# A change to a kernel

A Trainium2 kernel in raw Bass. Each change is traced through the code before it is run; then its result is given, and at the end why.

## The inputs

From the reference program:

~~~python
D_MODEL = 1024
BATCH = 1
SEQ = 256
DEPTH = 1
DEC_BATCH = 8
DEC_SEQ = 1
PAST_LEN = 2048
PAGE_SIZE = 128
SSD_HEADS = 16
SSD_HEADDIM = 64
SSD_D = SSD_HEADS * SSD_HEADDIM
SSD_GROUPS = 2
D_STATE = 128
CONV_W = 4
CONV_DIM = SSD_D + 2 * SSD_GROUPS * D_STATE
SSD_CHUNK = 64
HG_HEADS = 8
HG_DK = 128
HG_DV = 128
HG_D = HG_HEADS * HG_DV
HG_CHUNK = 32
D_MIX = SSD_D + HG_D
IN_SPLITS = (SSD_D, CONV_DIM, SSD_HEADS, HG_HEADS * HG_DK, HG_HEADS * HG_DK, HG_D, HG_D)
IN_COLS = sum(IN_SPLITS)
N_EGROUPS = 4
EXPERTS_PER_GROUP = 4
N_EXPERTS = N_EGROUPS * EXPERTS_PER_GROUP
EXPERT_FF = 512
TOP_K = 2
PLE_DIM = 256
EPS = 1e-6
kernel_name = 'hybrid_ssd_hgrn2_hmoe_decode_step'
~~~

The reference program's inputs, by name, type and shape:

~~~text
x_prompt: float32 [1, 256, 1024]
x_sample: float32 [8, 1, 1024]
state_ssm: float32 [1, 8, 16, 64, 128]
state_conv: float32 [1, 8, 3, 1536]
state_hgrn: float32 [1, 8, 8, 128, 128]
p_prompt: float32 [1, 1, 256, 256]
p_sample: float32 [1, 8, 1, 256]
norm_mix_w: float32 [1, 1024]
w_in: float32 [1, 1024, 6672]
conv_w: float32 [1, 4, 1536]
conv_b: float32 [1, 1536]
dt_bias: float32 [1, 16]
a_log: float32 [1, 16]
d_skip: float32 [1, 16]
ssd_norm_w: float32 [1, 1024]
lb_logits: float32 [2, 1024]
hg_norm_w: float32 [1, 1024]
w_out: float32 [1, 2048, 1024]
norm_ffn_w: float32 [1, 1024]
w_router_group: float32 [1, 1024, 4]
b_router_group: float32 [1, 4]
w_router_expert: float32 [1, 1024, 16]
b_router_expert: float32 [1, 4, 4]
w_exp_gate: float32 [1, 16, 1024, 512]
w_exp_up: float32 [1, 16, 1024, 512]
w_exp_down: float32 [1, 16, 512, 1024]
norm_ple_w: float32 [1, 1024]
w_ple_gate: float32 [1, 1024, 1024]
w_ple_proj: float32 [1, 256, 1024]
final_norm_w: float32 [1024]
~~~

## The kernel

This version passes the check below. Parts that the changes do not touch are left out, as marked.

~~~python
from contextlib import ExitStack
import concourse.bass as bass
import numpy as np
from concourse import mybir
ALU = mybir.AluOpType
ACT = mybir.ActivationFunctionType
AX = mybir.AxisListType
F32 = mybir.dt.float32
BF16 = mybir.dt.bfloat16
P = 128
D = 1024
NP_, NS = 256, 8
T = NP_ + NS
KT = D // P
# ... lines 15 to 52 left out
K_EPS = K_TOK + 3
# ... lines 54 to 82 left out
    def add(self, *name):
        self.at[name] = len(self.at)
# ... lines 85 to 108 left out
def make_jobs():
    a, v = JobList(), JobList()
    for ft in range(KT):
        a.add("xT", ft)
# ... lines 113 to 128 left out
    for tt in range(2):
        for half in range(2):
            v.add("xs", tt, half)
    for n in range(P_F - 4, P_V + 8):
        a.add("proj", n)
    for f in range(KT):
        v.add("y", f)
    for q in range(H // 4):
        for part in range(3):
            a.add("diff", q, part)
        if q == 2:
            for half in range(2):
                a.add("vs", half)
    for i in range(2):
        a.add("st", i)
    for tt in range(2):
        for half in range(2):
            a.add("vtok", tt, half)
    for h in range(HH):
        v.add("lv", h)
        v.add("off", h)
        if h:
            v.add("os", h - 1)
        if h == Y_NORM_AT:
            for g in range(G):
                a.add("yn", g)
        a.add("proj", P_Z + 2 * h)
        if h:
            for name in ("klt", "o", "sth"):
                a.add(name, h - 1)
        a.add("proj", P_Z + 2 * h + 1)
    for name in ("klt", "o", "sth"):
        a.add(name, HH - 1)
    v.add("os", HH - 1)
    v.add("ot")
    for h in range(HH):
        a.add("on", h)
    for c in range(KT):
        v.add("mix", c)
    a.add("norm", 1)
    v.add("rlog")
    v.add("rt")
    for tt in range(3):
        for half in range(2):
            a.add("ht", tt, half)
    v.add("cnt")
    v.add("idx")
    for i in range(2):
        v.add("tab", i)
    a.add("norm", 2)
# ... lines 179 to 187 stand in the diff
    ja, jv = make_jobs()
    ds = bass.ds
    def dram(name, shape):
        return nc.dram_tensor(name, shape, F32, kind="Internal").ap()
    bc_rows = dram("bc_rows", (NS, 2 * G * N))
    v_rows = dram("v_rows", (NS, HH * DV))
    h_rows = dram("h_rows", (T, D))
    pair_rows = dram("pair_rows", (TOP_K * T, D))
    h_halves = h_rows.rearrange("t (h c) -> (t h) c", h=2)
    pair_halves = pair_rows.rearrange("t (h c) -> (t h) c", h=2)
    w_in = ins["w_in"][0].rearrange("(k p) c -> p k c", p=P)
    w_out = ins["w_out"][0].rearrange("(k p) c -> p k c", p=P)
    w_pg = ins["w_ple_gate"][0].rearrange("(k p) c -> p k c", p=P)
    w_pp = ins["w_ple_proj"][0].rearrange("(k p) c -> p k c", p=P)
    ctx = ExitStack()
    with ctx:
        def sb(name, shape):
            return ctx.enter_context(nc.sbuf_tensor(name, shape, F32))
        def sem(name):
            return ctx.enter_context(nc.semaphore(name))
        K = sb("K", [P, K_N])
        ident = K[:, K_ID:K_ID + P]
        ones = K[:, K_ONES:K_ONES + P]
        eps = K[:, K_EPS:K_EPS + 1]
        xT = sb("xT", [P, KT, T])
        hT = sb("hT", [P, KT, T])
        sq = sb("sq", [P, KT, T])
        prm = sb("prm", [P, R_N + 8])
        rstd = sb("rstd", [P, 2, T])
        arena = sb("arena", [P, ARENA])
        used = [0]
        def carve(*shape, at=None):
            if at is not None:
                used[0] = at
            n = int(np.prod(shape))
            v = arena[:, used[0]:used[0] + n]
            used[0] += n
            assert used[0] <= ARENA, used[0]
            if len(shape) == 1:
                return v
            names = "abcd"[:len(shape)]
            return v.rearrange(f"p ({' '.join(names)}) -> p {' '.join(names)}",
                               **{c: s for c, s in zip(names, shape)})
        PR = carve(NPROJ, T)
        W = carve(2, 4096)
        smalls = carve(900)
        early = used[0]
# ... lines 235 to 335 left out
        sq_end = carve(KT, T)
# ... lines 337 to 377 left out
        chips = sb("chips", [P, 2])
# ... lines 379 to 384 left out
        bank = [ctx.enter_context(nc.psum_tensor(f"bank{i}", [P, 512], F32)) for i in range(8)]
        a_full, a_took = sem("a_full"), sem("a_took")
        v_full, v_took = sem("v_full"), sem("v_took")
# ... lines 388 to 395 left out
        sq_done, norm_done = sem("sq_done"), sem("norm_done")
        sq_sum, counting_ready, rv_ready = sem("sq_sum"), sem("counting_ready"), sem("rv_ready")
# ... lines 398 to 437 left out
        ld_pg, ld_pp, x_new = sem("ld_pg"), sem("ld_pp"), sem("x_new")
# ... lines 439 to 444 left out
        def _(eng):
# ... lines 446 to 451 left out
            for g, c in enumerate(starts):
# ... lines 453 to 455 left out
                if g >= 2:
                    eng.wait_ge(a_full, ja["proj", 4 * g - 5] + 1)
                eng.dma_start(W[:, g % 2].rearrange("p (k c) -> p k c", k=KT), w_in[:, :, c:c + 512]
                              ).then_inc(w_slot[g % 2], 16)
            def w_out_group(g):
                if g < 2:
                    eng.wait_ge(a_full, ja["proj", 4 * (11 + g) + 3] + 1)
                else:
                    eng.wait_ge(v_full, jv["mix", 2 * (g - 2) + 1] + 1)
# ... lines 465 to 501 left out
            eng.wait_ge(v_full, jv["os", HH - 1] + 1)
# ... lines 503 to 506 left out
            eng.wait_ge(v_full, jv["ot"] + 1)
# ... lines 508 to 514 left out
            eng.wait_ge(v_full, jv["mix", 5] + 1)
            load_up(2)
            load_down(3)
            eng.wait_ge(v_full, jv["mix", KT - 1] + 1)
# ... lines 519 to 580 left out
            for tt, (t0, n) in enumerate(TOK):
                if tt != 1:
                    eng.wait_ge(a_took, ja["out", tt, 1 if tt == 0 else 0] + 1)
                if tt:
                    eng.wait_ge(v_took, jv["out", tt, 1] + 1)
# ... lines 586 to 589 left out
        def _(eng):
# ... lines 591 to 597 left out
            eng.dma_start(rb[:, 0:4], ins["b_router_group"][0:1].to_broadcast([P, 4])).then_inc(ld_r, 16)
            eng.dma_start(rb[:, 4:20], ins["b_router_expert"][0:1].rearrange("o g e -> o (g e)").to_broadcast([P, E])
                          ).then_inc(ld_r, 16)
            eng.dma_start(outs[6][0, :, 0:2], ins["state_conv"][0, :, 1:3]).then_inc(store, 16)
            n_store = 1
            def s1_load(b):
                eng.dma_start(S1[:, b % 4], ins["state_ssm"][0, b].rearrange("h p n -> (h p) n")
                              .rearrange("(f q) n -> q f n", q=P)).then_inc(s1_in[b % 4], 16)
            def s1_store(b):
                eng.wait_ge(s1_new, KT * (b + 1))
                eng.dma_start(outs[5][0, b].rearrange("h p n -> (h p) n").rearrange("(f q) n -> q f n", q=P),
                              S1[:, b % 4]).then_inc(s1_out[b % 4], 16)
            def bc_load(b):
                eng.dma_start(BCb[b % 4], bc_rows[b:b + 1].to_broadcast([P, 2 * G * N])).then_inc(bcb_in[b % 4], 16)
            eng.wait_ge(w_slot[0], 16)
            for b in range(4):
                s1_load(b)
            eng.wait_ge(v_took, jv["bcs"] + 1)
            eng.dma_start(bc_rows, bcs[:, :]).then_inc(bcs_out, 16)
            eng.wait_ge(bcs_out, 16)
            for b in range(4):
                bc_load(b)
            eng.wait_ge(a_took, ja["tail", 2] + 1)
            eng.dma_start(outs[3][0, 0], tail[0:3]).then_inc(tail_out, 16)
            eng.dma_start(outs[6][0, :, 2], tail[3:11]).then_inc(tail_out, 16)
            for b in range(NS):
                if b + 4 < NS:
                    eng.wait_ge(s1_new, KT * (b + 1))
                    bc_load(b + 4)
                s1_store(b)
                if 1 <= b < NS - 3:
                    eng.wait_ge(s1_out[b - 1], 16)
                    s1_load(b + 3)
            def s2_load(b):
                eng.dma_start(S2[:, b % 2], ins["state_hgrn"][0, b].rearrange("h k v -> k h v")).then_inc(s2_in[b % 2], 16)
            def s2_store(b):
                eng.wait_ge(s2_new, HH * (b + 1))
                eng.dma_start(outs[7][0, b].rearrange("h k v -> k h v"), S2[:, b % 2]).then_inc(s2_out[b % 2], 16)
            def vb_load(b):
                eng.dma_start(vb[b % 2], v_rows[b:b + 1].to_broadcast([P, HH * DV])).then_inc(vb_in[b % 2], 16)
            fill = consts[:, K_N:K_N + ZEROS].rearrange("p (o t) -> p o t", o=1).to_broadcast([P, 8, ZEROS])
            eng.dma_start(pair_rows.rearrange("r d -> (r d)").rearrange("(p o t) -> p o t", p=P, o=8), fill
                          ).then_inc(zeroed, 16)
            for p in range(4):
                eng.wait_ge(s1_out[p], 16 * 2)
            for b in range(2):
                s2_load(b)
            eng.wait_ge(a_took, ja["vs", 1] + 1)
# ... lines 646 to 656 stand in the diff
                    vb_load(b + 2)
                    eng.wait_ge(v_full, jv["os", b] + 1)
                    eng.wait_ge(s2_out[b % 2], 16 * (b // 2 + 1))
                    s2_load(b + 2)
            eng.wait_ge(a_took, ja["sth", HH - 1] + 1)
            eng.dma_start(outs[4][0, 0].rearrange("h k v -> k h v"), stage_h).then_inc(store, 16)
            n_store += 1
            eng.wait_ge(store, 16 * n_store)
            eng.wait_ge(tail_out, 32)
            eng.wait_ge(st_out, 16)
            for p in range(2):
                eng.wait_ge(s2_out[p], 16 * 4)
            eng.memset(chips[:, 0:1], 0.0).then_inc(mixers_done, 1)
            eng.wait_ge(v_full, jv["mix", KT - 1] + 1)
            for p in range(2):
                eng.memset(xg[:, p], 0.0).then_inc(xg_clear, 1)
            def gather(m, t, base):
                p = t % 2
                if t >= 2:
                    eng.wait_ge(m.x_full, 2 * (t - 2) + 2)
                eng.indirect_dma_start(
                    out=o_xg[:, p], out_offset=None, in_=h_rows,
                    in_offset=bass.IndirectOffsetOnAxis(ap=row_of[:, 0, base + t:base + t + 1], axis=0),
                    bounds_check=T - 1, oob_is_err=False).then_inc(m.rows[p], 16)
            def scatter(m, t, base):
                p = t % 2
                eng.wait_ge(m.d_took, 2 * (t + 1))
                eng.indirect_dma_start(
                    out=pair_rows, out_offset=bass.IndirectOffsetOnAxis(ap=row_of[:, 1, base + t:base + t + 1], axis=0),
                    in_=o_ys[:, p], in_offset=None,
                    bounds_check=TOP_K * T - 1, oob_is_err=False).then_inc(m.sent[p], 16)
            def tokens(m, n, base):
                for t in range(n + 4):
                    if t < n:
                        gather(m, t, base)
                    if t >= 4:
                        scatter(m, t - 4, base)
            def gather_halves(t):
                p = t % 2
                if t >= 2:
                    eng.wait_ge(main.x_full, t - 1)
                at = row_of[:, 0, t:t + 1] if t else first_at[:, 0:1]
                eng.indirect_dma_start(
                    out=xg[:, p], out_offset=None, in_=h_halves,
                    in_offset=bass.IndirectOffsetOnAxis(ap=at, axis=0),
                    bounds_check=2 * T - 1, oob_is_err=False).then_inc(main.rows[p], 16)
            def scatter_halves(t):
                p = t % 2
                eng.wait_ge(main.d_took, t + 1)
                eng.indirect_dma_start(
                    out=pair_halves, out_offset=bass.IndirectOffsetOnAxis(ap=row_of[:, 1, t:t + 1], axis=0),
                    in_=ys[:, p], in_offset=None,
                    bounds_check=2 * TOP_K * T - 1, oob_is_err=False).then_inc(main.sent[p], 16)
            def move_tokens(first, stop):
                for t in range(first, stop):
                    if t == TAB0:
                        eng.wait_ge(tab_ready, 2)
                    if t < E:
                        gather_halves(t)
                    if t == 3:
                        eng.wait_ge(zeroed, 16)
                    if 3 <= t < SENT + 3:
                        scatter_halves(t - 3)
            eng.wait_ge(xg_clear, 2)
            eng.wait_ge(hrow_out, 48)
            eng.wait_ge(v_took, jv["idx"] + 1)
            gather_halves(0)
            eng.wait_ge(tab_ready, 1)
            move_tokens(1, CHECK + 3)
            crowded = eng.value_load(most[0:1, 0:1], min_val=0, max_val=T)
            with eng.If(crowded > CAP):
                eng.wait_ge(o_tab_took, 1)
                for p in range(2):
                    eng.wait_ge(main.sent[p], 16 * (CHECK // 2))
                tokens(over, 2 * E, E)
                for p in range(2):
                    eng.wait_ge(over.sent[p], 16 * E)
            move_tokens(CHECK + 3, SENT + 3)
            for p in range(2):
                eng.wait_ge(main.sent[p], 16 * ((SENT + 1 - p) // 2))
        @block.tensor
        def _(eng):
            mm = nc.tensor.matmul
            def bank_a(n):
                if not isinstance(n, int) or n >= 4:
                    eng.wait_ge(a_took, n - 3)
            def open_a(*name):
                n = ja[name]
                bank_a(n)
                return bank[n % 4]
            def open_v(*name):
                n = jv[name]
                if n >= 4:
                    eng.wait_ge(v_took, n - 3)
                return bank[4 + n % 4]
            def norm_sum(k, x):
                ps = open_a("norm", k)
                if k < 3:
                    eng.wait_ge(sq_sum, k * (KT - 1))
                    mm(ps[:, 0:T], ones, x, start=True, stop=True).then_inc(a_full, 1)
                    return
                eng.wait_ge(sq_sum, k * (KT - 1) - 1)
                mm(ps[:, 0:T], ones, x, start=True, stop=False)
                eng.wait_ge(sq_done, (k + 1) * KT)
                mm(ps[:, 0:T], ones, sq_end[:, KT - 1], start=False, stop=True).then_inc(a_full, 1)
            eng.wait_ge(ld_k, 16)
            eng.wait_ge(ld_mix, 16)
            nc.tensor.transpose(open_v("mixw")[:, 0:KT], mrow[0:KT], ident[0:KT, 0:KT]).then_inc(v_full, 1)
            for ft in range(KT):
                ps = open_a("xT", ft)
                for i, (t0, n) in enumerate(TOK):
                    if ft == 0:
                        eng.wait_ge(ld_x[i], 16)
                    last = nc.tensor.transpose(ps[:, t0:t0 + n], xtok[0:n, i, ft * P:(ft + 1) * P], ident[0:n, 0:n])
                last.then_inc(a_full, 1)
            def proj_tile(slot, j, first, n_bank, group=None):
                w = W[:, slot].rearrange("p (k c) -> p k c", k=KT)
                bank_a(first + j)
                ps = bank[(n_bank + j) % 4]
                for k in range(KT):
                    if group == 0 and j == 0:
                        eng.wait_ge(raw_ready, k + 1)
                    if group == 1 and j == 0:
                        eng.wait_ge(norm_done, k + 1)
                    x = RAW[:, k] if group == 0 else hT[:, k]
                    last = mm(ps[:, 0:T], w[:, k, j * P:(j + 1) * P], x, start=(k == 0), stop=(k == KT - 1))
                last.then_inc(a_full, 1)
            def proj_group(g):
                eng.wait_ge(w_slot[g % 2], 16 * (g // 2 + 1))
                for j in range(4):
                    n = ja["proj", 4 * g]
                    proj_tile(g % 2, j, n, n, g)
                    if g == 0 and j == 0:
                        eng.wait_ge(ld_prm, 16 * 8)
                        nc.tensor.transpose(open_v("prm")[:, 0:R_N], prow[0:R_N], ident[0:R_N, 0:R_N]).then_inc(v_full, 1)
                    if g == 0 and j == 1:
                        ps = open_v("norm", 0)
                        eng.wait_ge(first_sum, KT - 1)
                        mm(ps[:, 0:T], ones, sq[:, 0], start=True, stop=True).then_inc(v_full, 1)
            proj_group(0)
            eng.wait_ge(drow_ready, 1)
            nc.tensor.transpose(open_v("prmD")[:, 0:KT], drow[0:KT], ident[0:KT, 0:KT]).then_inc(v_full, 1)
            ps = open_v("cst")
            eng.wait_ge(ld_p, 32)
            for c in range(CT):
                last = nc.tensor.transpose(ps[:, 24 * c:24 * c + 24], crow[0:24, c * P:(c + 1) * P], ident[0:24, 0:24])
            last.then_inc(v_full, 1)
            for g in range(1, 3):
                proj_group(g)
            eng.wait_ge(ld_s, 48)
            ps = open_v("dt")
            for i, (t0, n) in enumerate(TOK):
                for k in range(KT):
                    last = mm(ps[0:n, H * i:H * i + H], hT[:, k, t0:t0 + n], wdt[:, k], start=(k == 0), stop=(k == KT - 1))
            last.then_inc(v_full, 1)
            proj_group(3)
            eng.wait_ge(silu_done, CT)
            ps = open_v("bcs")
            for j in range(4):
                last = nc.tensor.transpose(ps[0:NS, j * P:(j + 1) * P], CV[:, KT + j, NP_:T], ident)
            last.then_inc(v_full, 1)
            for g in range(G):
                ps = open_v("cb", g)
                mm(ps[:, 0:NP_], CV[:, KT + g, 0:P], CV[:, KT + G + g, 0:NP_], start=True, stop=True)
                mm(ps[:, NP_:384], CV[:, KT + g, P:NP_], CV[:, KT + G + g, P:NP_], start=True, stop=True
                   ).then_inc(v_full, 1)
            eng.wait_ge(dtx_ready, 2)
            ps = open_v("dts")
# ... lines 825 to 828 left out
            last.then_inc(v_full, 1)
            ps = open_a("btok")
# ... lines 831 to 834 left out
            last.then_inc(a_full, 1)
            ps = open_a("w")
# ... lines 837 to 840 left out
            mm(ps[:, 0:H], ones, av[:, 1], start=False, stop=True)
            mm(ps[:, H:2 * H], after, av[:, 1], start=True, stop=True)
            mm(ps[:, 2 * H:3 * H], after, av[:, 0], start=True, stop=True).then_inc(a_full, 1)
            for i in range(3):
                ps = open_a("tail", i)
                for j in range(4):
                    last = nc.tensor.transpose(ps[0:11, j * P:(j + 1) * P], PR[:, 4 * i + j, NP_ - 3:T], ident)
                last.then_inc(a_full, 1)
            for tt in range(2):
                for half in range(2):
                    ps = open_v("xs", tt, half)
# ... lines 852 to 854 left out
                    last.then_inc(v_full, 1)
# ... lines 856 to 862 left out
            def diff(q):
                heads = slice(4 * q, 4 * q + 4)
                eng.wait_ge(am_ready, 2)
                for part, (w, tile) in enumerate(((after, 0), (after, 1), (ones, 1))):
                    ps = open_a("diff", q, part)
                    mm(ps[:, :].rearrange("p (h l) -> p h l", h=4), w, AM[:, tile, heads], start=True, stop=True
                       ).then_inc(a_full, 1)
            def y_pair(f):
                ps = open_v("y", f)
# ... lines 872 to 878 left out
                last.then_inc(v_full, 1)
            def sample_values():
                for half in range(2):
                    ps = open_a("vs", half)
                    for j in range(4):
                        last = nc.tensor.transpose(ps[0:NS, j * P:(j + 1) * P], PR[:, P_V + 4 * half + j, NP_:T], ident)
                    last.then_inc(a_full, 1)
# ... lines 886 to 893 left out
            for i in range(2):
                ps = open_a("st", i)
# ... lines 896 to 900 left out
                last.then_inc(a_full, 1)
            for tt in range(2):
                for half in range(2):
                    ps = open_a("vtok", tt, half)
# ... lines 905 to 907 left out
                    last.then_inc(a_full, 1)
            for f in range(KT - 2, KT):
                y_pair(f)
            def levels(h):
                qk, hl = QK[h // 2 % 2], h % 2
                eng.wait_ge(qk_ready, 16 * (h // 2 + 1))
                ps = open_v("lv", h)
# ... lines 915 to 928 left out
                last.then_inc(v_full, 1)
                ps = open_v("off", h)
# ... lines 931 to 934 left out
                last.then_inc(v_full, 1)
            def decode_out(b):
                ps = open_v("os", b)
# ... lines 938 to 944 left out
                last.then_inc(v_full, 1)
            def decode_turn():
                ps = open_v("ot")
                eng.wait_ge(v_took, jv["os", HH - 1] + 1)
                for half in range(2):
                    last = nc.tensor.transpose(ps[:, DV * half:DV * half + DV], orow[:, DV * half:DV * half + DV], ident)
                last.then_inc(v_full, 1)
            def head_out(h):
                hl = h % 2
                hc = slice(h * P, (h + 1) * P)
                ps = open_a("klt", h)
# ... lines 956 to 958 left out
                last.then_inc(a_full, 1)
                ps = open_a("o", h)
                eng.wait_ge(v_took, jv["off", h] + 1)
                eng.wait_ge(at_moved, 2 * h + 2)
                mm(ps[:, 0:NP_], vtok[:, 0, hc], AT[:, hl, 0:NP_], start=True, stop=False, skip_group_check=True)
                mm(ps[:, P:NP_], vtok[:, 1, hc], AT[:, hl, NP_:384], start=False, stop=True, skip_group_check=True
                   ).then_inc(a_full, 1)
                ps = open_a("sth", h)
# ... lines 967 to 969 left out
                last.then_inc(a_full, 1)
            for h in range(HH):
# ... lines 972 to 974 left out
                if h == Y_NORM_AT:
                    for g in range(G):
                        ps = open_a("yn", g)
                        eng.wait_ge(sq_m, 1)
                        for j in range(4):
                            last = mm(ps[:, 0:T], ones, ysq[:, 4 * g + j], start=(j == 0), stop=(j == 3))
                        last.then_inc(a_full, 1)
# ... lines 982 to 992 left out
            def mix(c, ks):
                g = c // 2
                s = (13 + g) % 2
                if 0 in ks:
# ... lines 997 to 999 left out
                    ps = open_v("mix", c)
                ps = bank[4 + jv["mix", c] % 4]
# ... lines 1002 to 1007 left out
                if 15 in ks:
                    last.then_inc(v_full, 1)
# ... lines 1010 to 1013 left out
            for h in range(HH):
                ps = open_a("on", h)
                eng.wait_ge(sq_m, 2 + h // 4)
                mm(ps[:, 0:T], ones, osq[:, h], start=True, stop=True).then_inc(a_full, 1)
# ... lines 1018 to 1021 left out
            def router_part(k):
                ps = open_v("rlog") if k == 0 else bank[4 + jv["rlog"] % 4]
                eng.wait_ge(norm_done, KT + k + 1)
                last = mm(ps[0:20, 0:T], wr[:, k], hT[:, k], start=(k == 0), stop=(k == KT - 1))
                if k == KT - 1:
                    last.then_inc(v_full, 1)
            def turn_factors(ps, col):
                for i, (t0, n) in enumerate(TOK):
                    last = nc.tensor.transpose(ps[0:n, col + i:col + i + 1], rstd[0:1, 1, t0:t0 + n], ident[0:1, 0:1])
                return last
# ... lines 1032 to 1039 left out
            norm_sum(1, sq[:, 0])
            def h_row(i, half):
                t0, n = TOK[i]
                ps = open_a("ht", i, half)
                for j in range(4):
                    last = nc.tensor.transpose(ps[0:n, j * P:(j + 1) * P], hT[:, 4 * half + j, t0:t0 + n], ident)
                last.then_inc(a_full, 1)
            for half in range(2):
                h_row(0, half)
            ps = open_v("rt")
            eng.wait_ge(v_took, jv["rlog"] + 1)
# ... lines 1051 to 1053 left out
            turn_factors(ps, 60).then_inc(v_full, 1)
# ... lines 1055 to 1062 left out
            ps = open_v("cnt")
# ... lines 1064 to 1068 left out
            last.then_inc(v_full, 1)
            halves = [slice(CAP * c, CAP * c + CAP) for c in range(2)]
            ps = open_v("idx")
# ... lines 1072 to 1077 left out
            last.then_inc(v_full, 1)
            def table(name, first, turns):
                ps = open_v("tab", name)
# ... lines 1081 to 1086 left out
                last.then_inc(v_full, 1)
# ... lines 1088 to 1093 left out
            keep_busy(bank[4 + jv["tab", 0] % 4], 3)
# ... lines 1095 to 1197 left out
            def halves_act(t):
# ... lines 1199 to 1202 left out
                else:
                    eng.wait_ge(v_took, jv["tab", 1] + 1)
# ... lines 1205 to 1258 left out
                eng.wait_ge(acc_ready, 3)
                for ft in range(KT):
                    ps = open_sum(first + ft)
                    for i, (t0, n) in enumerate(TOK):
                        last = nc.tensor.transpose(ps[:, t0:t0 + n], pairs[0:n, i, 0, ft * P:(ft + 1) * P], ident[0:n, 0:n])
                    last.then_inc(sum_full, 1)
            eng.wait_ge(a_took, ja["ht", 2, 1] + 1)
            halves_rows(0)
            def turns(first, stop):
                for t in range(first, stop):
                    halves_gate_up(t)
                    if t == 0:
                        table(1, TAB0, E)
                    halves_rows(t + 1)
                    if t > first:
                        halves_down(t - 1)
                    halves_act(t)
                    if 1 <= t <= PLE_JOBS:
                        ple_job(t - 1)
                if stop == E - 1:
                    add_late()
                halves_down(stop - 1)
            turns(0, CHECK)
            eng.wait_ge(ple_took, PLE_JOBS)
            eng.wait_ge(tab_ready, 1)
            crowded = eng.value_load(most[0:1, 0:1], min_val=0, max_val=T)
            with eng.If(crowded > CAP):
                eng.wait_ge(main.d_took, CHECK)
                eng.wait_ge(main.t_took, CHECK)
                over_table(bank[4])
                eng.wait_ge(o_tab_took, 1)
                experts(over, 2 * E)
            turns(CHECK, E - 1)
            halves_gate_up(E - 1)
            add_pairs(KT)
            halves_act(E - 1)
            halves_down(E - 1)
            add_last(2 * KT)
            eng.wait_ge(sum_took, 3 * KT - 3)
            eng.wait_ge(ld_pg, 32)
            for c in range(KT):
                w = WP[:, c // 4].rearrange("p (k c) -> p k c", k=KT)
                ps = open_v("pg", c)
                for k in range(KT):
                    if c == 0:
                        eng.wait_ge(norm_done, 2 * KT + k + 1)
                    last = mm(ps[:, 0:T], w[:, k, (c % 4) * P:(c % 4 + 1) * P], hT[:, k], start=(k == 0), stop=(k == KT - 1))
                last.then_inc(v_full, 1)
# ... lines 1307 to 1327 stand in the diff
            activation = nc.scalar.activation
            def full(*name):
                n = ja[name]
                eng.wait_ge(a_full, n + 1)
                return bank[n % 4]
            eng.dma_start(mrow[0:KT], ins["norm_mix_w"][0].rearrange("(c p) -> c p", p=P)).then_inc(ld_mix, 16)
            for r, name, rows in ((R_CW, "conv_w", 48), (R_CB, "conv_b", 12), (R_SN, "ssd_norm_w", 8),
                                  (R_HN, "hg_norm_w", 8), (R_FFN, "norm_ffn_w", 8),
                                  (R_PLE, "norm_ple_w", 8)):
                src = ins[name][0]
                src = (src.rearrange("k (c p) -> (k c) p", p=P) if name == "conv_w"
                       else src.rearrange("(c p) -> c p", p=P))
                eng.dma_start(prow[r:r + rows], src).then_inc(ld_prm, 16)
            eng.dma_start(prow[R_FIN:R_FIN + 8], ins["final_norm_w"].rearrange("(c p) -> c p", p=P)).then_inc(ld_prm, 16)
            eng.dma_start(prow[R_LB:R_LB + 16], ins["lb_logits"].rearrange("r (c p) -> (r c) p", p=P)).then_inc(ld_prm, 16)
            eng.wait_ge(table_in, 1)
            activation(chips[:, 1:2], chips[:, 1:2], ACT.Sqrt)
            def root(k):
                activation(rstd[:, 1], full("norm", k)[:, 0:T], ACT.Sqrt, scale=1.0 / D, bias=eps).then_inc(a_took, 1)
            def square(c, sem_, count, to=sq):
                eng.wait_ge(sem_, count)
                activation(to[:, c], xT[:, c], ACT.Square).then_inc(sq_done, 1)
            for ft in range(KT):
                activation(xT[:, ft], full("xT", ft)[:, 0:T], ACT.Copy).then_inc(a_took, 1)
            for ft in range(KT):
                square(ft, a_took, ft + 1)
            eng.wait_ge(ld_kr, 16)
            eng.wait_ge(v_full, jv["norm", 0] + 1)
            eng.wait_ge(v_took, jv["prm"] + 1)
            activation(rstd[:, 1], bank[4 + jv["norm", 0] % 4][:, 0:T], ACT.Sqrt, scale=1.0 / D, bias=eps).then_inc(v_took, 1)
            eng.wait_ge(lb_in, 2)
            activation(lbt, lbt, ACT.Exp).then_inc(lb_exp, 1)
            eng.wait_ge(ld_s, 48)
            activation(aneg, alog, ACT.Exp).then_inc(lb_exp, 1)
            def proj(n, func=ACT.Copy):
                activation(PR[:, n], full("proj", n)[:, 0:T], func).then_inc(a_took, 1)
            def conv_silu(c):
                eng.wait_ge(conv_done, c + 1)
                activation(CV[:, c], CV[:, c], ACT.Silu).then_inc(silu_done, 1)
            for n in range(CT):
                if n >= 4:
                    eng.wait_ge(a_took, ja["proj", 3] + 1)
                    proj(n)
                if n >= 2:
                    conv_silu(n - 2)
            for c in (CT - 2, CT - 1):
                conv_silu(c)
            eng.wait_ge(sp, 1)
# ... lines 1376 to 1391 left out
            eng.wait_ge(v_full, jv["dts"] + 1)
# ... lines 1393 to 1412 left out
            for q in range(H // 4):
                if q == 1:
                    eng.wait_ge(tail_out, 32)
                if q >= 2:
                    eng.wait_ge(v_full, jv["y", 2 * (q - 2) + 1] + 1)
# ... lines 1418 to 1433 left out
            eng.wait_ge(v_full, jv["y", KT - 1] + 1)
# ... lines 1435 to 1444 left out
            def head_take(h):
# ... lines 1446 to 1450 left out
                if h == 0:
                    eng.wait_ge(v_took, jv["y", KT - 1] + 1)
# ... lines 1453 to 1456 left out
            for h in range(HH):
                if h == Y_NORM_AT:
                    eng.wait_ge(y_raw, 1)
                    activation(ysq, PR[:, 0:KT], ACT.Square).then_inc(sq_m, 1)
                    for g in range(G):
                        activation(rstd[:, g], full("yn", g)[:, 0:T], ACT.Ln, scale=1.0 / (SD // G), bias=eps
# ... lines 1463 to 1472 left out
            eng.wait_ge(v_took, jv["ot"] + 1)
# ... lines 1474 to 1476 left out
            for h in range(HH):
                activation(ms[:, h], full("on", h)[:, 0:T], ACT.Ln, scale=1.0 / DV, bias=eps).then_inc(a_took, 1)
# ... lines 1479 to 1481 left out
            for c in range(KT):
                square(c, v_took, jv["mix", c] + 1)
# ... lines 1484 to 1512 left out
                silu(m, n - 1, 1)
                turned_act(m, n - 1, 1)
            def halves_turned(t):
                p = t % 2
                eng.wait_ge(main.x_full, t + 1)
                activation(xgT[:, p].rearrange("p k c -> p (k c)"), bank[2 + p][:, :], ACT.Copy).then_inc(main.x_took, 1)
            def halves_silu(t):
                p = t % 2
                eng.wait_ge(main.gu_full, t + 1)
                if t >= 2:
                    eng.wait_ge(main.mul_done, t - 1)
                activation(sil[:, p], bank[p][:, 0:FF // 2], ACT.Silu).then_inc(main.silu_done, 1)
            def halves_turned_act(t):
                p = t % 2
                eng.wait_ge(main.t_full, t + 1)
                activation(actT[:, p].rearrange("p k c -> p (k c)"), bank[5][:, 0:2 * P], ACT.Copy
                           ).then_inc(main.t_took, 1)
            def ple_take(n):
                eng.wait_ge(ple_full, n + 1)
                activation(pT[:, n] if n < 2 else ple_in[n - 2], bank[4][:, 0:T], ACT.Copy).then_inc(ple_took, 1)
            eng.wait_ge(rtok_ready, 2)
            for i, (t0, n) in enumerate(TOK):
                for half in range(2):
                    activation(htok[0:n, i].rearrange("p (h q j) -> p q h j", h=2, j=4)[:, 64 * half:64 * half + 64],
                               full("ht", i, half)[0:n, :].rearrange("p (q h j) -> p q h j", h=2, j=4),
                               ACT.Copy, scale=rtok[0:n, 0, i:i + 1]).then_inc(a_took, 1)
                eng.wait_ge(a_took, ja["ht", i, 1] + 1)
                eng.dma_start(h_rows[t0:t0 + n], htok[0:n, i]).then_inc(hrow_out, 16)
            eng.wait_ge(r_in, 1)
            activation(rs[:, 1], rs[:, 0], ACT.Exp).then_inc(r_exp, 1)
            eng.wait_ge(r_in, 2)
            activation(rs[:, 9], rs[:, 8], ACT.Exp).then_inc(r_exp, 1)
            halves_turned(0)
            for t in range(E):
                if t == CHECK:
                    eng.wait_ge(tab_ready, 1)
                    crowded = eng.value_load(most[0:1, 0:1], min_val=0, max_val=T)
                    with eng.If(crowded > CAP):
                        experts(over, 2 * E)
                halves_silu(t)
                if t + 1 < E:
                    halves_turned(t + 1)
                halves_turned_act(t)
                if 1 <= t <= PLE_JOBS:
                    ple_take(t - 1)
            for n in range(KT):
                square(n, sum_took, 2 * KT + n + 1, sq_end)
            root(2)
# ... lines 1561 to 1569 stand in the diff
            for i in (0, 2):
                t0, n = TOK[i]
                for half in range(2 if i == 0 else 1):
                    activation(ostage[0:n, i, 512 * half:512 * half + 512], full("out", i, half)[0:n, :],
                               ACT.Copy, scale=rtok[0:n, 1, i:i + 1]).then_inc(a_took, 1)
        @block.vector
        def _(eng):
            own = {dve: 0, o_dve: 0}
            def link(ins_, chain=dve):
                own[chain] += 1
                ins_.then_inc(chain, 1)
                eng.wait_ge(chain, own[chain])
            def full(*name):
                n = jv[name]
                eng.wait_ge(v_full, n + 1)
                return bank[4 + n % 4]
            def took(*name):
                eng.wait_ge(v_took, jv[name] + 1)
            def tt(out, a, b, op=ALU.mult):
                return nc.vector.tensor_tensor(out, a, b, op)
            def ts(out, a, s1, op0, s2=None, op1=None):
                if op1 is None:
                    return nc.vector.tensor_scalar(out, a, s1, None, op0)
                return nc.vector.tensor_scalar(out, a, s1, s2, op0, op1)
            def stt(out, a, s, b, op0, op1):
                return nc.vector.scalar_tensor_tensor(out, a, s, b, op0, op1)
            def col(r):
                return prm[:, r:r + 1]
            def spread(x, n):
                rows = x.shape[0]
                return x.rearrange("p (h o) -> p h o", o=1).to_broadcast([rows, x.shape[1], n])
            def weighted(c, job, row):
                took(job, c)
                ts(hT[:, c], xT[:, c], col(row + c), ALU.mult).then_inc(norm_done, 1)
            def token_factors(k, ps):
                nc.vector.reciprocal(rtok[0:NS, k, 2:3], ps[0:NS, 2:3]).then_inc(rtok_ready, 1)
                return nc.vector.reciprocal(rtok[:, k, 0:2], ps[:, 0:2])
            nc.vector.memset(chips[:, 1:2], 1.0).then_inc(table_in, 1)
            nc.vector.tensor_copy(mixw, full("mixw")[:, 0:KT]).then_inc(v_took, 1)
            took("mixw")
            for ft in range(KT):
                eng.wait_ge(a_took, ja["xT", ft] + 1)
                ts(RAW[:, ft], xT[:, ft], mixw[:, ft:ft + 1], ALU.mult).then_inc(raw_ready, 1)
            for ft in range(1, KT):
                eng.wait_ge(sq_done, ft + 1)
                if ft > 1:
                    eng.wait_ge(first_sum, ft - 1)
# ... lines 1617 to 1621 left out
            def first_take(n):
                eng.wait_ge(a_full, ja["proj", n] + 1)
# ... lines 1624 to 1736 left out
            def tree(pair, first=0, stop=8):
# ... lines 1738 to 1742 left out
                if pair >= 2 and first == 0:
                    eng.wait_ge(v_full, jv["off", 2 * pair - 3] + 1)
# ... lines 1745 to 1764 left out
                if stop == 8:
                    if pair >= 2:
                        eng.wait_ge(a_full, ja["klt", 2 * pair - 3] + 1)
# ... lines 1768 to 1787 left out
            eng.wait_ge(a_full, ja["st", 1] + 1)
# ... lines 1789 to 1837 left out
            for h in range(HH):
                mask(h)
                if h >= 2:
                    eng.wait_ge(a_full, ja["o", h - 2] + 1)
# ... lines 1842 to 1888 left out
            def add_square(n, k=1, x=sq, tiles=range(KT)):
                eng.wait_ge(sq_done, k * KT + n + 1)
# ... lines 1891 to 1893 left out
            for c in range(KT):
                tt(xT[:, c], xT[:, c], full("mix", c)[:, 0:T], ALU.add).then_inc(v_took, 1)
# ... lines 1896 to 2073 left out
            def sum_add(n, ft):
# ... lines 2075 to 2077 left out
                tt(xT[:, ft], xT[:, ft], SUM_BANK[n % 4][:, 0:T], ALU.add).then_inc(sum_took, 1)
            def weigh(n):
                eng.wait_ge(sum_took, 2 * KT + n + 1)
                ts(hT[:, n], xT[:, n], col(R_PLE + n), ALU.mult).then_inc(norm_done, 1)
# ... lines 2082 to 2084 left out
            took("tab", 1)
            row_numbers(E - TAB0, TAB0, dve).then_inc(tab_ready, 1)
            eng.wait_ge(tab_ready, 2)
            for t in range(1, CHECK):
                halves_mul(t)
                halves_result(t - 1)
            halves_result(CHECK - 1)
            eng.wait_ge(tab_ready, 1)
            crowded = eng.value_load(most[0:1, 0:1], min_val=0, max_val=T)
            with eng.If(crowded > CAP):
                over_one_hots()
                eng.wait_ge(o_tab, 1)
                link(tables(bank[4], 2 * E, E), o_dve)
                row_numbers(2 * E, E, o_dve).then_inc(o_tab_took, 1)
                eng.wait_ge(o_tab_took, 1)
                for p in range(2):
                    eng.wait_ge(main.sent[p], 16 * (CHECK // 2))
                experts(over, 2 * E, E)
            eng.wait_ge(ple_full, PLE_JOBS)
            late_rows()
            halves_mul(CHECK)
            for t in range(CHECK + 1, E - 1):
                halves_mul(t)
                halves_result(t - 1)
            for n in range(KT):
                sum_add(n, LATE_ORDER[n])
            last_result(E - 2)
            eng.wait_ge(pair_in, 64)
            for i in range(3):
                n = TOK[i][1]
                tt(pairs[0:n, i, 0], pairs[0:n, i, 0], pairs[0:n, i, 1], ALU.add).then_inc(acc_ready, 1)
            halves_mul(E - 1)
            for ft in range(KT):
                sum_add(KT + ft, ft)
            last_result(E - 1)
            for n in range(KT):
                sum_add(2 * KT + n, n)
                if n:
                    weigh(n - 1)
            weigh(KT - 1)
            for c in range(1, KT):
                add_square(c, 2, sq_end)
            eng.wait_ge(a_took, ja["norm", 2] + 1)
            link(nc.vector.reciprocal(rstd[:, 0], rstd[:, 1]))
            def gate_in(c):
                tt(gs[:, c % 2], full("pg", c)[:, 0:T], rstd[:, 0]).then_inc(v_took, 1)
            def add_ple(c):
                eng.wait_ge(gs_out, c + 1)
# ... lines 2133 to 2138 stand in the diff
                if c >= 2:
                    add_square(c - 1, 3, sq_end)
                add_ple(c)
            token_factors(1, full("sd")).then_inc(v_took, 1)
            took("sd")
            for half in range(2):
                ts(ostage[:, 1, 512 * half:512 * half + 512], full("out", 1, half)[:, :], rtok[:, 1, 1:2], ALU.mult
                   ).then_inc(v_took, 1)
            eng.wait_ge(rtok_ready, 3)
            ts(ostage[0:NS, 2, 512:1024], full("out", 2, 1)[0:NS, :], rtok[0:NS, 1, 2:3], ALU.mult).then_inc(v_took, 1)
_INS = ["x_prompt", "x_sample", "state_ssm", "state_conv", "state_hgrn", "p_prompt", "p_sample", "norm_mix_w",
        "w_in", "conv_w", "conv_b", "dt_bias", "a_log", "d_skip", "ssd_norm_w", "lb_logits", "hg_norm_w",
        "w_out", "norm_ffn_w", "w_router_group", "b_router_group", "w_router_expert", "b_router_expert",
        "w_exp_gate", "w_exp_up", "w_exp_down", "norm_ple_w", "w_ple_gate", "w_ple_proj", "final_norm_w"]
_OUTS = [(1, NP_, D), (NS, 1, D), (1, 1, H, HD, N), (1, 1, 3, CONV), (1, 1, HH, DK, DV),
         (1, NS, H, HD, N), (1, NS, 3, CONV), (1, NS, HH, DK, DV)]
def kernel(**inputs):
    import concourse.bacc as bacc
    from concourse.bass_utils import run_bass_kernel_spmd
    nc = bacc.Bacc("TRN2", target_bir_lowering=False, num_devices=1, dynamic_dma_scratch_size=SCRATCH)
    arrays, ins = {}, {}
    for name in _INS:
        x = np.ascontiguousarray(inputs[name])
        arrays[f"in_{name}"] = x
        ins[name] = nc.dram_tensor(f"in_{name}", x.shape, mybir.dt.from_np(x.dtype), kind="ExternalInput").ap()
    arrays["constants"] = constants()
    consts = nc.dram_tensor("constants", (P, K_N + ZEROS), F32, kind="ExternalInput").ap()
    outs = [nc.dram_tensor(f"out_{i}", shape, F32, kind="ExternalOutput").ap() for i, shape in enumerate(_OUTS)]
    build(nc, ins, outs, consts)
    r = run_bass_kernel_spmd(nc, [arrays], core_ids=[0])
    return tuple(r.results[0][f"out_{i}"] for i in range(len(_OUTS)))
~~~

## The check

Each version is built for the chip and then run in the instruction-level simulator with its race detector on. The run must end, and the outputs must be finite and agree with the reference within bounds. A version can fail by a data race, a semaphore race, a deadlock, NaN or inf, wrong values, a read of memory that it has not written, or a refusal by the build. The simulator fills memory that was never written with NaN and refuses most reads of bytes that still belong to an earlier tile.

## Change 1, to the kernel above

~~~diff
--- before.py
+++ after.py
@@ -179,9 +179,10 @@
     for c in range(KT):
         v.add("pg", c)
     a.add("norm", 3)
-    v.add("sd")
-    for tt in range(3):
-        for half in range(2):
+    for half in range(2):
+        if half:
+            v.add("sd")
+        for tt in range(3):
             (v if tt == 1 or (tt == 2 and half) else a).add("out", tt, half)
     return a, v
 def build(nc, ins, outs, consts):
@@ -646,11 +647,11 @@
             eng.dma_start(v_rows, vss).then_inc(vs_out, 16)
             eng.wait_ge(vs_out, 16)
             vb_load(0)
-            eng.wait_ge(v_took, jv["y", KT - 1] + 1)
-            vb_load(1)
             eng.wait_ge(a_took, ja["st", 1] + 1)
             eng.dma_start(outs[2][0, 0].rearrange("h p n -> (h p) n").rearrange("(f q) n -> q f n", q=P),
                           stage).then_inc(st_out, 16)
+            eng.wait_ge(v_took, jv["y", KT - 1] + 1)
+            vb_load(1)
             for b in range(NS):
                 s2_store(b)
                 if b + 2 < NS:
@@ -1307,21 +1308,21 @@
                 if c == 1:
                     eng.wait_ge(sum_took, 3 * KT)
                     norm_sum(2, sq_end[:, 0])
-            norm_sum(3, sq_end[:, 0])
             def out_row(ps, i, half):
                 t0, n = TOK[i]
                 eng.wait_ge(norm_done, 3 * KT + 4 * half + 4)
                 for j in range(4):
                     last = nc.tensor.transpose(ps[0:n, j * P:(j + 1) * P], fT[:, 4 * half + j, t0:t0 + n], ident)
                 return last
-            for half in range(2):
-                out_row(open_a("out", 0, half), 0, half).then_inc(a_full, 1)
+            out_row(open_a("out", 0, 0), 0, 0).then_inc(a_full, 1)
+            out_row(open_v("out", 1, 0), 1, 0).then_inc(v_full, 1)
+            out_row(open_a("out", 2, 0), 2, 0).then_inc(a_full, 1)
+            norm_sum(3, sq_end[:, 0])
             ps = open_v("sd")
             eng.wait_ge(a_took, ja["norm", 3] + 1)
             turn_factors(ps, 0).then_inc(v_full, 1)
-            for half in range(2):
-                out_row(open_v("out", 1, half), 1, half).then_inc(v_full, 1)
-            out_row(open_a("out", 2, 0), 2, 0).then_inc(a_full, 1)
+            out_row(open_a("out", 0, 1), 0, 1).then_inc(a_full, 1)
+            out_row(open_v("out", 1, 1), 1, 1).then_inc(v_full, 1)
             out_row(open_v("out", 2, 1), 2, 1).then_inc(v_full, 1)
         @block.scalar
         def _(eng):
@@ -1561,9 +1562,9 @@
             for c in range(KT):
                 eng.wait_ge(v_took, jv["pg", c] + 1)
                 activation(gs[:, c % 2], gs[:, c % 2], ACT.Sigmoid).then_inc(gs_out, 1)
-                if c == KT - 1:
-                    activation(chips[:, 1:2], eps, ACT.Sqrt)
-                square(c, x_new, c + 1, sq_end)
+                if c < KT - 1:
+                    square(c, x_new, c + 1, sq_end)
+            activation(chips[:, 1:2], eps, ACT.Sqrt)
             root(3)
             eng.wait_ge(rtok_ready, 3)
             eng.wait_ge(v_took, jv["sd"] + 1)
@@ -2133,6 +2134,8 @@
                 link(tt(gs[:, c % 2], gs[:, c % 2], ple_in[c]))
                 tt(xT[:, c], xT[:, c], gs[:, c % 2], ALU.add).then_inc(x_new, 1)
                 eng.wait_ge(x_new, c + 1)
+                if c == KT - 1:
+                    tt(sq_end[:, c], xT[:, c], xT[:, c]).then_inc(sq_done, 1)
                 ts(fT[:, c], xT[:, c], col(R_FIN + c), ALU.mult).then_inc(norm_done, 1)
             for c in range(KT):
                 gate_in(c)
~~~

### Trace

1. The hunks in order.
- make_jobs: the tail of the `v` list becomes pg 0–7, out(1,0), sd, out(1,1), out(2,1). The tail of the `a` list becomes norm 3, out(0,0), out(2,0), out(0,1). It sets bank numbers and the thresholds on `a_full`, `a_took`, `v_full`, `v_took`.
- GpSimd queue: the `stage` store moves ahead of the wait on y and `vb_load(1)`.
- TensorE tail: out(0,0), out(1,0), out(2,0) are issued before `norm_sum(3, ...)`; then sd, out(0,1), out(1,1), out(2,1).
- ScalarE: the square of c = 7 is dropped; the dummy `Sqrt` moves after the loop, before `root(3)`.
- VectorE: `add_ple(7)` writes `sq_end[:, 7]` and increments `sq_done`.

2. GpSimd hunk. Does the earlier wait create a cycle? `eng.wait_ge(a_took, ja["st", 1] + 1)` needs TensorE's st jobs, which are issued before `for f in range(KT - 2, KT): y_pair(f)`, and a ScalarE take whose lines are left out. `vb_load(1)` keeps its own wait on y and still precedes the `for b in range(NS)` loop, so the values of `vb_in[1]` keep their order. Printed lines show no harm here.

3. The square of c = 7. Old writer: ScalarE, after `x_new` 8. New writer: VectorE, after `eng.wait_ge(x_new, c + 1)` with c = 7, so `xT[:, 7]` has completed. The operands are three fp32 SBUF tiles in a `tensor_tensor`, an ordinary VectorE form. The earlier user of `sq_end[:, 7]` is `add_square(7, 2, sq_end)` on VectorE; `eng.wait_ge(a_took, ja["norm", 2] + 1)` stands between, reached through the `sq_sum` wait of `norm_sum(2)`. That closes the overwrite.

4. Counts on `sq_done`. The third round starts at 24. ScalarE squares 0–6 bring it to 31, and VectorE's increment to 32. `add_square(6, 3)` waits for 3·8 + 6 + 1 = 31, and it precedes `add_ple(7)` on VectorE, so the VectorE increment comes after all seven ScalarE ones. No wait can be met by a mixture. `norm_sum(3)` waits `sq_sum` 3·7 − 1 = 20, given by 7 + 7 + 6, and then `sq_done` 32. The sums agree.

5. Banks of the `a` tail. Let N be the index of norm 3; norm 2 is N − 1, and out(0,0), out(2,0), out(0,1) are N+1, N+2, N+3. `bank_a` waits `a_took` N − 2 for out(0,0), N − 1 for out(2,0), N − 3 for norm 3, N for out(0,1). The last needs root(2) only, so none of these waits hangs. The four jobs have four different banks.

6. Does the count on `a_full` still name its job? TensorE now completes out(0,0) first, taking `a_full` from N to N+1, then out(2,0) to N+2, then norm 3 to N+3. ScalarE executes `activation(rstd[:, 1], full("norm", k)[:, 0:T], ACT.Sqrt, ...)`, and `full` does `eng.wait_ge(a_full, n + 1)` with n = N. The threshold N+1 is therefore met by out(0,0), before norm 3 has completed. The job number and the issue order disagree.

7. Can something else hold `root(3)` back until norm 3 is done? out(0,0) waits `norm_done` 3·8 + 4 = 28, so it can run once fT 0–3 are written. ScalarE reaches `root(3)` after sigmoid 7, square 6 and the dummy `Sqrt`. Sigmoid 7 waits only for pg 7's `v_took`; square 6 waits `x_new` 7. On VectorE, `add_ple(7)` waits `gs_out` 8, the increment of sigmoid 7, and only then performs the linked multiply, the add to `xT`, and the new square. norm 3's closing matmul waits `sq_done` 32, from that square. Previously ScalarE's own square 7 and the properly numbered `a_full` stood in the way; both are gone.

8. Hence the ScalarE read of `bank[N % 4]` and the closing TensorE write of that bank have no chain of waits between them in either direction: the write depends on sigmoid 7, not on `root(3)`, and the read depends on out(0,0). The opening matmul, which waits on `sq_sum` 20, is likewise not waited for by `root(3)`. After sigmoid 7, ScalarE has just the dummy `Sqrt` to do, while VectorE has three operations and TensorE a matmul. The read can take a partial sum or older contents. The Trainium skill's PSUM page states that TensorE writing and ScalarE reading the same bank and quadrant at once is a collision and that the hardware does not arbitrate. This is a data race in PSUM on the printed lines.

9. Rest of the `a` tail. ScalarE takes out(0,0), out(0,1), out(2,0), while job order is out(0,0), out(2,0), out(0,1). The wait for out(0,1) is `a_full` N+4, which is all four jobs, so these reads would be safe. The store for tt = 0 waits `a_took` N+4, which includes out(2,0); harmless, as that copy needs nothing from the store.

10. The `v` tail. Let B be the index of out(1,0), and so the `v_took` count after the eight gate takes; sd is B+1. TensorE issues out(1,0) then sd, so `full("sd")`, waiting `v_full` B+2, is right. VectorE, however, takes sd first: `token_factors(1, full("sd")).then_inc(v_took, 1)` brings `v_took` to B+1. Next comes `took("sd")`, which waits for `jv["sd"] + 1` = B+2.

11. Who supplies that last increment? The next ones are the `ostage` writes of out(1,0) and out(1,1), on VectorE itself and after `took("sd")`. ScalarE's printed `v_took` increment is the one of norm 0, long before, and ScalarE also waits `eng.wait_ge(v_took, jv["sd"] + 1)`. So with one increment per job, as the old threshold required, VectorE waits for itself and ScalarE follows: a hang on every schedule.

12. Order of the two. `root(3)` comes before sd: TensorE's `eng.wait_ge(a_took, ja["norm", 3] + 1)` needs the take made by `root(3)`, and VectorE reaches `took("sd")` only after sd is full. Both sides of the unordered pair, the read and the closing matmul, are reachable without the stuck wait: the matmul needs `sq_done` 32, which VectorE gives before sd.

13. Weighing. The unordered ScalarE read of norm 3's bank is present on every schedule and is met before VectorE stops. The hang in `took("sd")` is equally certain but later, and is the rival should the run report the stop ahead of the race. Wrong factors would follow from the same early read. The forecast is failure by a data race on PSUM.

Verdict before the run: it fails with a data race (chance of passing: 2 in 100).

### Result

The version failed with a data race.

~~~text
PsumBankConflict: PSUM bank conflict (core 0): PE WRITE(bank3) and the earlier Activation READ(bank3) both use PSUM bank 3, partitions 0-31, and nothing orders them: the earlier instruction is Activation instruction #410 and engine PE is only synchronized with Activation instructions through #407.
Prior Instruction I-4786 : ACT Activation wait:S[a_full]>=128 out=[dt.float32@rstd_set+264:[[528, 128], [1, 264]]] in=[dt.float32@bank3_set:[[512, 128], [1, 264]], dt.float32@K_set+2055:[[2057, 128], [1, 1]], 0.0009765625, 0] func=ActivationFunctionType.Sqrt  update:S[a_took]++1
Current Instruction I-3945 :  PE Matmult wait:S[sq_sum]>=20 out=[dt.float32@bank3_set:[[512, 128], [1, 264]]] in=[dt.float32@arena_set+25032:[[46536, 128], [1, 264]], dt.float32@K_set+256:[[2057, 128], [1, 128]]] start_tensor_calc=True stop_tensor_calc=False tile_size=(128, 128) tile_position=(0, 0) 
~~~

## Why change 1 failed

Another version passed the same check. Against the failing version:

~~~diff
--- before.py
+++ after.py
@@ -179,10 +179,9 @@
     for c in range(KT):
         v.add("pg", c)
     a.add("norm", 3)
-    for half in range(2):
-        if half:
-            v.add("sd")
-        for tt in range(3):
+    v.add("sd")
+    for tt in range(3):
+        for half in range(2):
             (v if tt == 1 or (tt == 2 and half) else a).add("out", tt, half)
     return a, v
 def build(nc, ins, outs, consts):
@@ -750,7 +749,7 @@
                 if n >= 4:
                     eng.wait_ge(v_took, n - 3)
                 return bank[4 + n % 4]
-            def norm_sum(k, x):
+            def norm_sum(k, x, jobs=1):
                 ps = open_a("norm", k)
                 if k < 3:
                     eng.wait_ge(sq_sum, k * (KT - 1))
@@ -759,7 +758,7 @@
                 eng.wait_ge(sq_sum, k * (KT - 1) - 1)
                 mm(ps[:, 0:T], ones, x, start=True, stop=False)
                 eng.wait_ge(sq_done, (k + 1) * KT)
-                mm(ps[:, 0:T], ones, sq_end[:, KT - 1], start=False, stop=True).then_inc(a_full, 1)
+                mm(ps[:, 0:T], ones, sq_end[:, KT - 1], start=False, stop=True).then_inc(a_full, jobs)
             eng.wait_ge(ld_k, 16)
             eng.wait_ge(ld_mix, 16)
             nc.tensor.transpose(open_v("mixw")[:, 0:KT], mrow[0:KT], ident[0:KT, 0:KT]).then_inc(v_full, 1)
@@ -1314,14 +1313,14 @@
                 for j in range(4):
                     last = nc.tensor.transpose(ps[0:n, j * P:(j + 1) * P], fT[:, 4 * half + j, t0:t0 + n], ident)
                 return last
-            out_row(open_a("out", 0, 0), 0, 0).then_inc(a_full, 1)
-            out_row(open_v("out", 1, 0), 1, 0).then_inc(v_full, 1)
-            out_row(open_a("out", 2, 0), 2, 0).then_inc(a_full, 1)
-            norm_sum(3, sq_end[:, 0])
+            out_row(open_a("out", 0, 0), 0, 0)
+            out_row(open_v("out", 1, 0), 1, 0)
+            out_row(open_a("out", 2, 0), 2, 0)
+            norm_sum(3, sq_end[:, 0], 2)
             ps = open_v("sd")
             eng.wait_ge(a_took, ja["norm", 3] + 1)
-            turn_factors(ps, 0).then_inc(v_full, 1)
-            out_row(open_a("out", 0, 1), 0, 1).then_inc(a_full, 1)
+            turn_factors(ps, 0).then_inc(v_full, 2)
+            out_row(open_a("out", 0, 1), 0, 1).then_inc(a_full, 2)
             out_row(open_v("out", 1, 1), 1, 1).then_inc(v_full, 1)
             out_row(open_v("out", 2, 1), 2, 1).then_inc(v_full, 1)
         @block.scalar
~~~

`root(3)` reads the bank of norm 3 through `full`, whose test is `eng.wait_ge(a_full, n + 1)`. Change 1 left norm 3 first in the tail of the `a` list but issued out(0,0) and out(2,0), each with `.then_inc(a_full, 1)`, ahead of `norm_sum(3, ...)`. The message prints `a_full` >=128, so norm 3 is job 127, in bank3. The 128th increment now comes from out(0,0). ScalarE's read therefore ran before norm 3's opening matmul.

That matmul waits `sq_sum` >=20, which reaches ScalarE only through square 6. Counting back from the read, #410, over the dummy Sqrt and sigmoid 7 gives square 6 as #407, exactly the limit in the message.

The deciding rule is in the code: a count of `n + 1` shows job n done only if job n is issued no later than the instruction that brings the count there. The repair drops the increments of the early rows and lets the final norm matmul add 2. 128 then cannot come before the sum is finished. This is a cure: the PSUM page has matmuls complete in program order, so that increment also covers out(0,0).

A chip could be harmed, since nothing orders the two there either: `rstd` could come from old or partial bank contents, and the PSUM page calls an overlapping TensorE write and ScalarE read of one bank and quadrant a collision that is not arbitrated.

The trace in hindsight. Step 6 decided it, with steps 7 and 8 ruling out any other order. Step 8 even names the opening matmul, the write in the message.

The result settles the order raised in step 12: the race is reported before any stop. The second fault, `took("sd")` waiting for an increment that VectorE itself has yet to make, was not run; the printed lines bear it out, B+1 against B+2. The passing version does not have it: `v.add("sd")` again precedes the out jobs, so sd's own take meets the wait, and `turn_factors(ps, 0).then_inc(v_full, 2)` covers sd and out(1,0).

Step 2 leaned on a left-out ScalarE take and step 4 on the left-out body of `add_square`; neither decided the forecast.

To carry over. When producers are reissued in another order under a counting semaphore, list the increments in issue order beside the job numbers the consumers wait for. Do this for the filled count and the taken count alike, since the consumer's own order matters too.
